# A change to a kernel

A Trainium2 kernel in raw Bass. Each change is traced through the code before it is run; then its result is given, and at the end why.

## The inputs

From the reference program:

~~~python
D_MODEL = 1024
BATCH = 1
SEQ = 1024
DEPTH = 1
CHUNK = 64
Q_BLOCK = 128
PLE_DIM = 256
D_FF = 4 * D_MODEL
EPS = 1e-6
GLA_HEADS = 4
GLA_DK = D_MODEL // 16
GLA_DV = D_MODEL // 8
GLA_GATE_RANK = 16
GLA_TAU = 16.0
GLA_WIDTH = GLA_HEADS * GLA_DV
MLA_HEADS = 8
MLA_NOPE = 64
MLA_ROPE = 32
MLA_V = 64
MLA_QK = MLA_NOPE + MLA_ROPE
MLA_Q_RANK = 256
MLA_KV_RANK = 128
MLA_WIDTH = MLA_HEADS * MLA_V
ROPE_THETA = 10000.0
D_MIX = GLA_WIDTH + MLA_WIDTH
IN_SPLITS = (GLA_HEADS * GLA_DK, GLA_HEADS * GLA_DK, GLA_WIDTH, GLA_GATE_RANK,
             GLA_WIDTH, MLA_Q_RANK, MLA_KV_RANK, MLA_ROPE)
D_IN = (GLA_HEADS * GLA_DK * 2 + GLA_WIDTH * 2 + GLA_GATE_RANK
        + MLA_Q_RANK + MLA_KV_RANK + MLA_ROPE)
CTX_LEN = 256
GRID_W = 64
N_MIXERS = 3
N_ATTN = (DEPTH + 2) // N_MIXERS
N_FNET = (DEPTH + 1) // N_MIXERS
N_RWKV = DEPTH // N_MIXERS
NORM_EPS = 1e-6
DA_HEADS = 8
DA_HEAD_DIM = D_MODEL // DA_HEADS // 2
ROPE_BASE = 10000.0
SUBLN_EPS = 1e-5
FN_GROUPS = 8
def setup_inputs(seed=0):
    out = dict(first_inputs(seed))
    for name, value in second_inputs(seed + 1).items():
        if name != "x":
            out[name + "_2"] = value
    return out
def setup_inputs(seed=0):
    import zlib
    import numpy as np
    out = dict(_drawn_inputs(seed))
    spreads = {}
    factors = {'gla_gate_b': 3.049,
     'mla_q_norm': 7.237,
     'mla_kv_norm': 3.843,
     'qk_norm_q': 6.832,
     'qk_norm_k': 6.745,
     'ple_norm': 4.795,
     'b_ple_gate': 4.874,
     'ctx_2': 8.0,
     'c_ctx_2': 7.507,
     'norm_gain_2': 8.0,
     'ada_b_2': 8.0,
     'final_gain_2': 7.722,
     'da_lam_q_2': 8.0,
     'da_lam_k_2': 8.0,
     'da_subln_gain_2': 22.15}
    for name, (base, spread) in spreads.items():
        noise = np.random.default_rng([zlib.crc32(name.encode()), seed]).standard_normal(out[name].shape)
        drawn = base * np.exp(spread * noise) if base else spread * noise
        out[name] = jnp.asarray(drawn.astype(out[name].dtype))
    for name, factor in factors.items():
        out[name] = (out[name] * factor).astype(out[name].dtype)
    return out
~~~

## The kernel

This version passes the check below. Parts that the changes do not touch are left out, as marked.

~~~python
from contextlib import ExitStack
import concourse.bass as bass
from concourse import mybir
F32 = mybir.dt.float32
F32R = mybir.dt.float32r
I32 = mybir.dt.int32
ALU = mybir.AluOpType
ACT = mybir.ActivationFunctionType
AX = mybir.AxisListType
P = 128
S = 1024
D = 1024
# ... lines 13 to 17 left out
CT = CTX // P
EPS = 1e-6
GH, GDK, GDV, GR = 4, 64, 128, 16
# ... lines 21 to 27 left out
class Chip:
# ... lines 29 to 32 left out
    def sb(self, name, shape, dt=F32, ctx=None):
        return (ctx or self.ctx).enter_context(self.nc.sbuf_tensor(name, shape, dt))
# ... lines 35 to 37 left out
    def banks(self, name, ctx, n=8):
        return [ctx.enter_context(self.nc.psum_tensor(f"{name}{i}", [P, NCOL], F32)) for i in range(n)]
# ... lines 40 to 64 left out
    c.minus_half = c.sb("minus_half", [P, 64])
# ... lines 66 to 81 left out
def norm_transpose(nc, chip, name, gain, bias=None, load=None, src=None, dst=None, tiles=TT):
    c = chip
    src = c.H if src is None else src
# ... lines 85 to 95 left out
        banks = c.banks(f"{name}_ps", ctx)
# ... lines 97 to 101 left out
        turned = c.sem(f"{name}_turned", ctx)
# ... lines 103 to 231 left out
def product(nc, out, terms, cols, last_inc=None, ready=None):
# ... lines 233 to 243 left out
def project_to_dram(nc, chip, name, groups):
    c = chip
    with ExitStack() as ctx:
# ... lines 247 to 249 left out
        banks = c.banks(f"{name}_ps", ctx)
# ... lines 251 to 284 left out
        def _(act):
# ... lines 286 to 291 left out
            for n, (g, o) in enumerate(outs):
                _, by_feature, _, func, scale = groups[g]
# ... lines 294 to 297 left out
                nc.scalar.activation(ring[:, n % RING, 0:width], banks[n % 8][:, 0:width], func,
                                     scale=scale(o)).then_inc(copied, 1)
# ... lines 300 to 313 left out
def latent_prepare(nc, chip, a, d):
# ... lines 315 to 318 left out
    with ExitStack() as ctx:
        sb = lambda n, s, dt=F32: c.sb("mp_" + n, s, dt, ctx=ctx)
# ... lines 321 to 347 left out
        banks = c.banks("mp_ps", ctx)
        loaded = sem("loaded")
        wloaded = sem("wloaded")
        act_step, dve_step, pool_step = sem("act_step"), sem("dve_step"), sem("pool_step")
# ... lines 352 to 358 left out
        roped, turned, hi_ready, lo_ready = sem("roped"), sem("turned"), sem("hi_ready"), sem("lo_ready")
# ... lines 360 to 365 left out
        def _(sp):
# ... lines 367 to 377 left out
            for t in range(TT):
# ... lines 379 to 381 left out
                for q in range(2):
                    sp.wait_ge(lo_ready, 4 * t + 2 * (q + 1))
                    cols = slice(t * P, (t + 1) * P)
# ... lines 385 to 391 left out
        def _(pool):
# ... lines 393 to 403 left out
            for t in range(TT):
# ... lines 405 to 409 left out
                nc.gpsimd.tensor_tensor(rsh[:, b], msh[:, b],
                                        c.minus_half[:, 0:16].rearrange("p (a b) -> p a b", a=2),
                                        ALU.pow).then_inc(head_rstd, 1)
        @block.scalar
        def _(act):
            for n, rows in enumerate(w_rows):
                act.wait_ge(wloaded, 16 * (n + 1))
                nc.scalar.activation(w_dst[n][0], w_f[:, 0, 0:rows.shape[1]], ACT.Copy).then_inc(w_hi_ready, 1)
# ... lines 418 to 429 left out
            for n in range(6):
# ... lines 431 to 433 left out
                nc.scalar.activation(cT_hi[:, j, h * NCOL:(h + 1) * NCOL], banks[n][:], ACT.Copy,
                                     scale=gc[:, j:j + 1]).then_inc(c_hi, 1)
            for t in range(TT):
# ... lines 437 to 450 left out
                for g in range(2):
                    nc.scalar.activation(v_hi[:, 4 * g:4 * g + 4, :],
                                         banks[2 + g][:].rearrange("p (h n) -> p h n", h=4)[:, :, MNOPE:],
                                         ACT.Copy).then_inc(v_hi_ready, 1)
                for m in range(4):
                    q, g = divmod(m, 2)
                    act.wait_ge(turned, 4 * t + m + 1)
                    if t:
                        act.wait_ge(q_out, 64 * t)
                    nc.scalar.activation(qk_hi[:, q, 4 * g:4 * g + 4, :],
                                         banks[4 + m][0:MQK].rearrange("p (h n) -> p h n", h=4),
                                         ACT.Copy).then_inc(hi_ready, 1)
        @block.vector
        def _(dve):
            steps = [0]
            def step(ins):
                steps[0] += 1
                ins.then_inc(dve_step, 1)
                dve.wait_ge(dve_step, steps[0])
# ... lines 470 to 506 left out
            for t in range(TT):
                b = t % 2
                dve.wait_ge(squares, 4 * t + 2)
                nc.vector.tensor_reduce(out=ssh[:, b, 0], in_=junk[:, 0:768].rearrange("p (h n) -> p h n", h=MH),
                                        op=ALU.add, axis=AX.X).then_inc(head_ss_q, 1)
                dve.wait_ge(squares, 4 * t + 4)
                step(nc.vector.tensor_reduce(out=ssh[:, b, 1], in_=junk[:, 0:512].rearrange("p (h n) -> p h n", h=MH),
                                             op=ALU.add, axis=AX.X))
                nc.vector.tensor_scalar(ssh[:, b, 1], ssh[:, b, 1], ss[:, 2, t:t + 1], None, ALU.add)\
                    .then_inc(head_ss, 1)
                dve.wait_ge(v_hi_ready, 2 * t + 2)
                for g in range(2):
                    last = nc.vector.tensor_tensor(
                        v_lo[:, 4 * g:4 * g + 4, :],
                        banks[2 + g][:].rearrange("p (h n) -> p h n", h=4)[:, :, MNOPE:],
                        v_hi[:, 4 * g:4 * g + 4, :].bitcast(F32), ALU.subtract)
# ... lines 523 to 525 left out
                for g in range(2):
                    hs = slice(4 * g, 4 * g + 4)
                    nc.vector.tensor_tensor(nrm[:, b, 0, hs], banks[g][:, 0:QW].rearrange("p (h n) -> p h n", h=4),
                                            rs[:, 0, hs].unsqueeze(2).to_broadcast([P, 4, MQK]), ALU.mult)\
                        .then_inc(dve_step, 1)
                    nc.vector.tensor_tensor(nrm[:, b, 1, hs, 0:MNOPE],
                                            banks[2 + g][:].rearrange("p (h n) -> p h n", h=4)[:, :, 0:MNOPE],
                                            rs[:, 1, hs].unsqueeze(2).to_broadcast([P, 4, MNOPE]), ALU.mult)\
                        .then_inc(dve_step, 1)
                steps[0] += 4
                step(nc.vector.tensor_tensor(nrm[:, b, 1, :, MNOPE:],
                                             zc[:, t, 400:432].unsqueeze(1).to_broadcast([P, MH, MROPE]),
                                             rs[:, 1].unsqueeze(2).to_broadcast([P, MH, MROPE]), ALU.mult))
                for q, g in ((0, gq), (1, gk)):
                    x = nrm[:, b, q]
                    step(nc.vector.tensor_tensor(x, x, g[:].unsqueeze(1).to_broadcast([P, MH, MQK]), ALU.mult))
# ... lines 542 to 544 left out
                    for m, (u, v) in enumerate(((x1, cs), (x2, sn), (x2, cs), (x1, sn))):
                        nc.vector.tensor_tensor(rop[:, b, m], u, v, ALU.mult).then_inc(dve_step, 1)
                    steps[0] += 4
                    dve.wait_ge(dve_step, steps[0])
                    nc.vector.tensor_tensor(x1, rop[:, b, 0], rop[:, b, 1], ALU.subtract).then_inc(roped, 1)
                    nc.vector.tensor_tensor(x2, rop[:, b, 2], rop[:, b, 3], ALU.add).then_inc(roped, 1)
                for m in range(4):
                    q, g = divmod(m, 2)
                    dve.wait_ge(hi_ready, 4 * t + m + 1)
                    nc.vector.tensor_tensor(qk_lo[:, q, 4 * g:4 * g + 4, :],
                                            banks[4 + m][0:MQK].rearrange("p (h n) -> p h n", h=4),
                                            qk_hi[:, q, 4 * g:4 * g + 4, :].bitcast(F32), ALU.subtract)\
                        .then_inc(lo_ready, 1)
        @block.tensor
        def _(pe):
            for t in range(TT):
                pe.wait_ge(c_scaled, 2 * t + 2)
                h, u = divmod(t, 4)
# ... lines 563 to 568 left out
            def up(t):
                tok = slice(t * P, (t + 1) * P)
# ... lines 571 to 573 left out
                for g in range(2):
                    product(nc, banks[g][:, 0:QW],
                            [((cT_hi[:, k, tok], cT_lo[:, k, tok]),
                              (wq_hi[:, k, g * QW:(g + 1) * QW], wq_lo[:, k, g * QW:(g + 1) * QW]))
                             for k in range(2)], QW)
                for g in range(2):
                    last = product(nc, banks[2 + g][:],
                                   [((cT_hi[:, 2, tok], cT_lo[:, 2, tok]),
                                     (wk_hi[:, g * KVW:(g + 1) * KVW], wk_lo[:, g * KVW:(g + 1) * KVW]))], KVW)
                last.then_inc(up_ready, 1)
            for t in range(TT):
                up(t)
                for q in range(2):
                    pe.wait_ge(roped, 4 * t + 2 * (q + 1))
                    for g in range(2):
                        if t:
                            pe.wait_ge(lo_ready, 4 * (t - 1) + 2 * q + g + 1)
                        for h in range(4):
                            last = nc.tensor.transpose(banks[4 + 2 * q + g][0:MQK, h * P:(h + 1) * P],
                                                       nrm[:, t % 2, q, 4 * g + h, :], c.ident[:])
                        last.then_inc(turned, 1)
def gated_linear_attention(nc, chip, a, d):
    c = chip
    CH = 4
    UT = CH * P
    UNITS = [(h, p) for h in range(TT // CH) for p in range(GH // 2)]
# ... lines 600 to 605 stand in the diff
        qT, kT = sb("qT", [P, 2, S]), sb("kT", [P, 2, S])
        v = c.H[:, 0:TT // 2, :].rearrange("p a (b n) -> p (a b) n", n=GH * GDV)
        gate = c.H[:, TT // 2:TT, :].rearrange("p a (b n) -> p (a b) n", n=GH * GDV)
        glow = sb("glow", [P, TT, GR])
        glowT = sb("glowT", [GR, S])
        w2 = sb("w2", [GR, 2 * P])
        gb = sb("gb", [P, 2])
        gain = sb("gain", [P, GDV])
        masks = sb("masks", [P, NQ, P])
        reset = sb("reset", [P, UT])
        low, mag, b = sb("low", [P, UT]), sb("mag", [P, UT]), sb("b", [P, UT])
        diff = sb("diff", [P, 2, UT])
        expo = sb("expo", [P, 2, UT])
        expn = sb("expn", [P, UT])
        qs = sb("qs", [P, 2, NQ + 1, UT])
        ks = sb("ks", [P, 2, NQ + 1, UT])
# ... lines 622 to 632 stand in the diff
        gl_turned, gl_ready, pre_ready = sem("gl_turned"), sem("gl_ready"), sem("pre_ready")
        act_step, dve_step, pool_step = sem("act_step"), sem("dve_step"), sem("pool_step")
        mag_ready, low_ready, ln_ready, b_ready = sem("mag_ready"), sem("low_ready"), sem("ln_ready"), sem("b_ready")
        diff_ready, exp_ready, q_used, k_used = sem("diff_ready"), sem("exp_ready"), sem("q_used"), sem("k_used")
        scored, mask_ready, st_ready, st_used = sem("scored"), sem("mask_ready"), sem("st_ready"), sem("st_used")
        kd_turned, kdt_ready, update_ready, state_ready = (
            sem("kd_turned"), sem("kdt_ready"), sem("update_ready"), sem("state_ready"))
        o_squared, o_summed, o_rstd, o_done = (
            sem("o_squared"), sem("o_summed"), sem("o_rstd"), sem("o_done"))
        turned, hi_ready, lo_ready = sem("turned"), sem("hi_ready"), sem("lo_ready")
        block = ctx.enter_context(nc.Block())
        @block.sync
        def _(sp):
            for place, src in (
                (glow[:], d["zc"][:, :, 0:GR].rearrange("t p n -> p t n")), (w2[:], a["gla_gate_w2"][0]),
                (gb[:], a["gla_gate_b"][0].rearrange("(k p) -> p k", p=P)), (masks[:], a["gla_masks"]),
                (gain[:], a["gla_out_norm"].to_broadcast([P, GDV])),
                (qT[:], d["gqk"][0:2].rearrange("k p s -> p k s")), (kT[:], d["gqk"][2:4].rearrange("k p s -> p k s")),
                (v, d["gv"].rearrange("t p n -> p t n")), (gate, d["gr"].rearrange("t p n -> p t n")),
            ):
                sp.dma_start(place, src).then_inc(loaded, 16)
        @block.gpsimd
        def _(pool):
            steps = [0]
            def step(ins):
                steps[0] += 1
                ins.then_inc(pool_step, 1)
                pool.wait_ge(pool_step, steps[0])
            step(nc.gpsimd.memset(reset[:], 1.0))
            nc.gpsimd.memset(reset[:].rearrange("p (c t) -> p c t", t=P)[:, :, 0:1], 0.0).then_inc(ready0, 1)
            nc.gpsimd.memset(state[:], 0.0).then_inc(ready0, 1)
            pool.wait_ge(loaded, 16 * 9)
            for t in range(TT):
                last = nc.gpsimd.tensor_tensor(gate[:, t].rearrange("p (h n) -> p h n", h=GH),
# ... lines 667 to 691 stand in the diff
            nc.scalar.activation(glowT[:, 0:NCOL], banks[0][0:GR, :], ACT.Copy).then_inc(gl_ready, 1)
            nc.scalar.activation(glowT[:, NCOL:S], banks[1][0:GR, :], ACT.Copy).then_inc(gl_ready, 1)
            steps = [0]
            def step(ins):
# ... lines 696 to 712 stand in the diff
                        act.wait_ge(k_used, 5 * u + 1)
                    elif u:
                        act.wait_ge(q_used, 5 * u)
# ... lines 716 to 737 stand in the diff
                nc.scalar.activation(o_sq[:], banks[3 + n % 2][:, 0:2 * GDV], ACT.Square).then_inc(o_squared, 1)
            def out(u):
                h, p = UNITS[u]
                for i in range(2):
# ... lines 742 to 754 stand in the diff
            def step(ins):
                steps[0] += 1
                ins.then_inc(dve_step, 1)
                dve.wait_ge(dve_step, steps[0])
            dve.wait_ge(loaded, 16 * 9)
            dve.wait_ge(ready0, 3)
            def difference(slot, block_len, ref, sign=1):
                bb = b[:].rearrange("p (n t) -> p n t", t=block_len)
                rr = bb[:, :, ref:ref + 1].to_broadcast([P, UT // block_len, block_len])
# ... lines 764 to 817 stand in the diff
                    rows, cols = slice(64 * hd, 64 * hd + 64), slice(GDV * hd, GDV * (hd + 1))
                    last = nc.vector.scalar_tensor_tensor(
                        out=state[rows, p, cols], in0=state[rows, p, cols], scalar=dec[rows, u % 2, i:i + 1],
# ... lines 821 to 835 stand in the diff
                h, p = UNITS[u]
                for i in range(2):
                    dve.wait_ge(hi_ready, 2 * u + i + 1)
# ... lines 839 to 851 stand in the diff
            for t in range(TT):
                last = nc.tensor.transpose(banks[t // 4][0:GR, (t % 4) * P:(t % 4 + 1) * P], glow[:, t, :], c.ident[:])
            last.then_inc(gl_turned, 1)
            pe.wait_ge(gl_ready, 2)
            pe.wait_ge(ready0, 2)
            def gates(u):
                h, p = UNITS[u]
                if u:
# ... lines 860 to 871 stand in the diff
                if n:
                    pe.wait_ge(kdt_ready, n)
                nc.tensor.transpose(banks[5][:, 0:P], ks[:, par, NQ, tok], c.ident[:]).then_inc(kd_turned, 1)
                for hd in range(2):
                    m = 2 * n + hd
                    rows = slice(64 * hd, 64 * hd + 64)
                    if m >= 2:
                        pe.wait_ge(st_ready, m - 1)
                    for lv in range(NQ):
                        last = nc.tensor.matmul(banks[1 + m % 2][:, lv * P:(lv + 1) * P], ks[rows, par, lv, tok],
# ... lines 882 to 891 stand in the diff
                nc.tensor.matmul(ob[:, 0:2 * GDV], qs[:, par, NQ, tok], state[:, p], start=True, stop=True,
                                 skip_group_check=True)
# ... lines 894 to 900 stand in the diff
            def out(u):
                pe.wait_ge(o_done, (u + 1) * CH)
                for hd in range(2):
# ... lines 904 to 919 stand in the diff
    HEADS_OUT = GH * GDV // P
    QT = S // P
    N = MH * QT
    first_chunk = []
    m = 0
    for n in range(N + 1):
        first_chunk.append(m)
        m += (n % QT) // 4 + 1
    with ExitStack() as ctx:
        sb = lambda n, s, dt=F32: c.sb("ma_" + n, s, dt, ctx=ctx)
        sem = lambda n: c.sem("ma_" + n, ctx)
# ... lines 931 to 940 left out
        mask = sb("mask", [1, 2, P], F32R)
        scores = [ctx.enter_context(nc.psum_tensor(f"ma_scores{i}", [P, S], F32)) for i in range(2)]
# ... lines 943 to 945 left out
        mask_ready, scored, max_ready, nb_ready, exp_ready = (
            sem("mask_ready"), sem("scored"), sem("max_ready"), sem("nb_ready"), sem("exp_ready"))
        inv_ready, diag_ready, turned, hi_ready, lo_ready = (
            sem("inv_ready"), sem("diag_ready"), sem("turned"), sem("hi_ready"), sem("lo_ready"))
# ... lines 950 to 954 left out
        def _(sp):
            sp.dma_start(c.H[:], a["x"][0].rearrange("(t p) n -> p t n", p=P)).then_inc(x_loaded, 16)
            for h in range(MH):
                if h >= 2:
                    sp.wait_ge(o_ready, 2 * (h - 1))
                for place, src in ((q_hi[:, h % 2], d["mqk_hi"][0, h]), (q_lo[:, h % 2], d["mqk_lo"][0, h]),
# ... lines 961 to 963 left out
                    sp.dma_start(place.bitcast(F32), src).then_inc(loaded[h % 2], 16)
# ... lines 965 to 972 left out
        def _(pe):
            pe.wait_ge(mask_ready, 4)
            def score(n):
                h, qt = divmod(n, QT)
# ... lines 977 to 979 left out
                if n >= 2:
                    pe.wait_ge(exp_ready, n - 1)
                q = slice(qt * P, (qt + 1) * P)
                keys = (qt + 1) * P
                for at in range(0, keys, NCOL):
                    end = min(at + NCOL, keys)
                    out = scores[n % 2][:, at:end]
# ... lines 987 to 989 left out
                last = nc.tensor.matmul(scores[n % 2][:, keys - P:keys], mask[:, 0], mask[:, 1], start=False,
                                        stop=True, skip_group_check=True)
                last.then_inc(scored, 1)
            def turn(n, i):
# ... lines 994 to 1002 left out
                last.then_inc(turned, 1)
            def values(m):
                h, half = divmod(m, 2)
# ... lines 1006 to 1030 left out
        def _(act):
            act.wait_ge(mask_ready, 3)
            nc.scalar.activation(mask[:], mask_f[:], ACT.Copy).then_inc(mask_ready, 1)
            def exp(n):
                keys = (n % QT + 1) * P
                act.wait_ge(nb_ready, n + 1)
                if n >= 3:
                    act.wait_ge(turned, first_chunk[n - 2])
                nc.scalar.activation(prob[:, n % 3, 0:keys], scores[n % 2][:, 0:keys], ACT.Exp, scale=SCALE,
                                     bias=nb[:, n % 2:n % 2 + 1], accum_out=sums[:, n % 2:n % 2 + 1])\
                    .then_inc(exp_ready, 1)
            def high(n):
                qt = n % QT
                q = slice((qt % 4) * P, (qt % 4 + 1) * P)
                for i in range(qt // 4 + 1):
                    m = first_chunk[n] + i
                    j, e = 4 * i, min(4 * i + 4, qt + 1)
                    act.wait_ge(turned, m + 1)
                    nc.scalar.activation(pT_hi[:, j:e, q],
                                         turn_bank[m % 3][:, 0:(e - j) * P].rearrange("p (j q) -> p j q", q=P),
                                         ACT.Copy).then_inc(hi_ready, 1)
            def out(m):
                h, half = divmod(m, 2)
                act.wait_ge(o_ready, m + 1)
                if m:
                    act.wait_ge(o_sum_ready, m)
                nc.scalar.activation(o_low[:], o_bank[0][MV:2 * MV, :], ACT.Copy).then_inc(o_low_ready, 1)
                act.wait_ge(o_sum_ready, m + 1)
                rows = slice(64 * (h % 2), 64 * (h % 2) + 64)
                nc.scalar.activation(c.Xhi[rows, HEADS_OUT + h // 2, half * NCOL:(half + 1) * NCOL], o_sum[:],
                                     ACT.Copy).then_inc(o_hi, 1)
# ... lines 1062 to 1071 left out
        def _(dve):
            def row_max(n):
                keys = (n % QT + 1) * P
# ... lines 1075 to 1080 left out
            def invert(n):
                i = slice(n % 2, n % 2 + 1)
                dve.wait_ge(exp_ready, n + 1)
# ... lines 1084 to 1086 left out
            def low(n):
                qt = n % QT
                q = slice((qt % 4) * P, (qt % 4 + 1) * P)
                for i in range(qt // 4 + 1):
# ... lines 1091 to 1093 left out
                    nc.vector.tensor_tensor(pT_lo[:, j:e, q],
                                            turn_bank[m % 3][:, 0:(e - j) * P].rearrange("p (j q) -> p j q", q=P),
                                            pT_hi[:, j:e, q].bitcast(F32), ALU.subtract).then_inc(lo_ready, 1)
            def out(m):
                h, half = divmod(m, 2)
                dve.wait_ge(o_low_ready, m + 1)
                if m:
                    dve.wait_ge(o_lo, m)
                nc.vector.tensor_tensor(o_sum[:], o_bank[0][0:MV, :], o_low[:], ALU.add).then_inc(o_sum_ready, 1)
                dve.wait_ge(o_hi, m + 1)
                rows = slice(64 * (h % 2), 64 * (h % 2) + 64)
                cols = slice(half * NCOL, (half + 1) * NCOL)
                nc.vector.tensor_tensor(c.Xlo[rows, HEADS_OUT + h // 2, cols], o_sum[:],
                                        c.Xhi[rows, HEADS_OUT + h // 2, cols].bitcast(F32), ALU.subtract)\
                    .then_inc(o_lo, 1)
# ... lines 1109 to 1122 left out
def project_into_residual(nc, chip, name, weights, gate=None):
    c = chip
    groups = [[weights[k * P:(k + 1) * P, n * NCOL:(n + 1) * NCOL] for k in range(KT)] for n in range(HALVES)]
    with ExitStack() as ctx:
# ... lines 1127 to 1132 left out
        part = c.sb(f"{name}_part", [P, 2, NCOL], ctx=ctx) if gate is not None else None
        banks = c.banks(f"{name}_ps", ctx)
# ... lines 1135 to 1149 left out
        def _(pe):
            for n, (g, t) in enumerate(outs):
                if n >= 8:
                    pe.wait_ge(added, n - 7)
                tok = slice(t * P, (t + 1) * P)
# ... lines 1155 to 1159 left out
        def _(dve):
            if gate is not None:
                dve.wait_ge(gate_loaded, 16)
            for n, (g, t) in enumerate(outs):
                cols = slice(g * NCOL, (g + 1) * NCOL)
                dve.wait_ge(result_ready, n + 1)
                src = banks[n % 8][:]
                if gate is not None:
                    nc.vector.tensor_tensor(part[:, n % 2], src, gate_sb[:, cols], ALU.mult).then_inc(gated, 1)
                    dve.wait_ge(gated, n + 1)
                    src = part[:, n % 2]
                nc.vector.tensor_tensor(c.H[:, t, cols], c.H[:, t, cols], src, ALU.add).then_inc(added, 1)
def mlp(nc, chip, a):
# ... lines 1173 to 1175 left out
    with ExitStack() as ctx:
        sb = lambda n, s, dt=F32: c.sb("mlp_" + n, s, dt, ctx=ctx)
# ... lines 1178 to 1241 left out
        def _(dve):
            for g in range(G):
# ... lines 1244 to 1253 left out
                for o in range(DOWN):
                    n = g * DOWN + o
                    t, half = divmod(o, HALVES)
                    cols = slice(half * NCOL, (half + 1) * NCOL)
# ... lines 1258 to 1261 left out
        def _(pe):
            for g in range(G):
# ... lines 1264 to 1273 left out
                for o in range(DOWN):
                    n = g * DOWN + o
                    t, half = divmod(o, HALVES)
                    tok = slice(t * P, (t + 1) * P)
# ... lines 1278 to 1286 left out
def ple(nc, chip, a):
# ... lines 1288 to 1291 left out
    for half in range(HALVES):
        cols = slice(half * NCOL, (half + 1) * NCOL)
        groups.append([proj[k * P:(k + 1) * P, cols] for k in range(PK)])
        groups.append([gate_w[k * P:(k + 1) * P, cols] for k in range(KT)])
    with ExitStack() as ctx:
        sb = lambda n, s, dt=F32: c.sb("ple_" + n, s, dt, ctx=ctx)
# ... lines 1298 to 1302 left out
        bias = sb("bias", [P, D])
        logit = sb("logit", [P, 2, NCOL])
        banks = c.banks("ple_ps", ctx)
        loaded, bias_loaded = [sem(f"loaded{i}") for i in range(2)], sem("bias_loaded")
        turned, hi_ready, lo_ready = sem("turned"), sem("hi_ready"), sem("lo_ready")
# ... lines 1308 to 1324 left out
        def _(pe):
# ... lines 1326 to 1333 left out
            for half in range(HALVES):
                for t in range(TT):
                    n = half * TT + t
                    tok = slice(t * P, (t + 1) * P)
# ... lines 1338 to 1385 left out
        sb = lambda n, s, dt=F32: c.sb("mod_" + n, s, dt, ctx=ctx)
# ... lines 1387 to 1392 left out
        banks = c.banks("mod_ps", ctx)
        cloaded, loaded = sem("cloaded"), [sem(f"loaded{i}") for i in range(2)]
        cond_ready, ones_ready, row_ps, row_ready, turned, wide_ready = (
            sem("cond_ready"), sem("ones_ready"), sem("row_ps"), sem("row_ready"), sem("turned"), sem("wide_ready"))
# ... lines 1397 to 1465 left out
        sb = lambda n, s, dt=F32: c.sb("dp_" + n, s, dt, ctx=ctx)
# ... lines 1467 to 1473 left out
        banks = c.banks("dp_ps", ctx, BANKS)
        turn = [ctx.enter_context(nc.psum_tensor(f"dp_turn{i}", [P, 2 * NCOL], F32)) for i in range(2)]
        loaded = sem("loaded")
        dve_step, doubled, roped, turned, hi_ready, lo_ready, stored = (
            sem("dve_step"), sem("doubled"), sem("roped"), sem("turned"), sem("hi_ready"), sem("lo_ready"), sem("stored"))
# ... lines 1479 to 1581 left out
            def step(ins):
                steps[0] += 1
                ins.then_inc(dve_step, 1)
                dve.wait_ge(dve_step, steps[0])
# ... lines 1586 to 1628 left out
def differential_attention(nc, chip, a, d):
    c = chip
    K = S + CTX
    KB = K // P
    QT = S // P
    N = DH * QT
    SCALE = DD ** -0.5
    CHUNKS = -(-KB // 4)
# ... lines 1637 to 1639 left out
        sb = lambda n, s, dt=F32: c.sb("da_" + n, s, dt, ctx=ctx)
# ... lines 1641 to 1651 left out
        scores = [ctx.enter_context(nc.psum_tensor(f"da_scores{i}", [P, 3 * NCOL], F32)) for i in range(2)]
# ... lines 1653 to 1656 left out
        scored, max_ready, nb_ready, exp_ready = sem("scored"), sem("max_ready"), sem("nb_ready"), sem("exp_ready")
        inv_ready, ratio_ready, diag_ready, prob_ready, rest_scaled, rest_ready = (
            sem(x) for x in ("inv_ready", "ratio_ready", "diag_ready", "prob_ready", "rest_scaled", "rest_ready"))
        turned, hi_ready, lo_ready = sem("turned"), sem("hi_ready"), sem("lo_ready")
# ... lines 1661 to 1754 left out
            def out(m):
                act.wait_ge(o_ready, m + 1)
                if m >= 2:
                    act.wait_ge(o_stored[m % 2], 16 * (m // 2))
                nc.scalar.activation(o_sb[:, m % 2], turn_bank[m % 2][:], ACT.Copy)\
                    .then_inc(o_copied, 1)
# ... lines 1761 to 1858 left out
        sb = lambda n, s, dt=F32: c.sb("hp_" + n, s, dt, ctx=ctx)
# ... lines 1860 to 1867 left out
        gate, part = sb("gate", [P, D]), sb("part", [P, NCOL])
        sum_bank = c.banks("hp_sum", ctx, 1)[0]
        wide_bank = c.banks("hp_wide", ctx, 2)
        banks = c.banks("hp_ps", ctx, BANKS)
# ... lines 1872 to 1928 left out
            def square(n):
                half, h = divmod(n, DH)
                act.wait_ge(o_loaded[h], 16 * (half + 1))
                if n >= 2:
                    act.wait_ge(summed, n - 1)
                nc.scalar.activation(sq[:, n % 2], o[:, h], ACT.Square).then_inc(squared, 1)
# ... lines 1935 to 2053 left out
        sb = lambda n, s, dt=F32: c.sb("fn_" + n, s, dt, ctx=ctx)
# ... lines 2055 to 2185 left out
~~~

## The check

Each version is built for the chip and then run in the instruction-level simulator with its race detector on. The run must end, and the outputs must be finite and agree with the reference within bounds. A version can fail by a data race, a semaphore race, a deadlock, NaN or inf, wrong values, a read of memory that it has not written, or a refusal by the build. The simulator fills memory that was never written with NaN and refuses most reads of bytes that still belong to an earlier tile.

## Change 1, to the kernel above

~~~diff
--- before.py
+++ after.py
@@ -600,6 +600,7 @@
     LEVELS = (64, 32, 16)
     TAU = 16.0
     NQ = len(LEVELS) + 1
+    CHUNKS = len(UNITS) * CH
     with ExitStack() as ctx:
         sb = lambda n, s, dt=F32: c.sb("gla_" + n, s, dt, ctx=ctx)
         sem = lambda n: c.sem("gla_" + n, ctx)
@@ -622,11 +623,11 @@
         dec = sb("dec", [P, 2, CH])
         state = sb("state", [P, 2, 2 * GDV])
         masked = sb("masked", [P, 2, NQ, P])
-        st = sb("st", [P, 2, P])
-        kdt = sb("kdt", [P, P])
+        st = sb("st", [P, 4, P])
+        kdt = sb("kdt", [P, 2, P])
         o_sq = sb("o_sq", [P, 2 * GDV])
-        o_ss, o_ms, o_rs = sb("o_ss", [P, 2]), sb("o_ms", [P, 2]), sb("o_rs", [P, 2])
-        on = sb("on", [P, CH, 2 * GDV])
+        o_ss, o_ms, o_rs = sb("o_ss", [P, 2]), sb("o_ms", [P, 2]), sb("o_rs", [P, 2, 2])
+        on = sb("on", [P, 2, CH, 2 * GDV])
         banks = c.banks("gla_ps", ctx)
         loaded = sem("loaded")
         ready0 = sem("ready0")
@@ -667,25 +668,28 @@
                                                gate[:, t].rearrange("p (h n) -> p h n", h=GH),
                                                gain[:].unsqueeze(1).to_broadcast([P, GH, GDV]), ALU.mult)
             last.then_inc(ready0, 1)
-            def prep(u):
+            def prep(u, part):
                 h, p = UNITS[u]
                 kk = kT[:, p, h * UT:(h + 1) * UT]
-                if u >= 2:
+                if u >= 2 and part == 1:
                     pool.wait_ge(st_used, 2 * CH * (u - 1))
-                for i, (slot, dst) in enumerate(((0, 0), (1, 1), (0, 2), (2, 3), (1, 4))):
-                    pool.wait_ge(exp_ready, 7 * u + (1, 2, 3, 5, 7)[i])
-                    src = expn[:] if slot == 2 else expo[:, slot]
+                for need, src, dst in ((), ((1, expo[:, 0], 0), (2, expo[:, 1], 1)), ((3, expo[:, 0], 2), (5, expn[:], 3)),
+                                       ((7, expo[:, 1], 4),))[part]:
+                    pool.wait_ge(exp_ready, 7 * u + need)
                     nc.gpsimd.tensor_tensor(ks[:, u % 2, dst], kk, src, ALU.mult).then_inc(k_used, 1)
             def chunk(n):
                 pool.wait_ge(o_summed, n + 1)
                 step(nc.gpsimd.tensor_scalar(o_ms[:], o_ss[:], 1.0 / GDV, EPS, ALU.mult, ALU.add))
-                nc.gpsimd.tensor_tensor(o_rs[:], o_ms[:], c.minus_half[:, 0:2], ALU.pow).then_inc(o_rstd, 1)
-            prep(0)
-            for u in range(len(UNITS)):
+                if n >= 2:
+                    pool.wait_ge(o_done, n - 1)
+                nc.gpsimd.tensor_tensor(o_rs[:, n % 2], o_ms[:], c.minus_half[:, 0:2], ALU.pow).then_inc(o_rstd, 1)
+            for i in range(CH):
+                prep(0, i)
+            for n in range(CHUNKS):
+                u, i = divmod(n, CH)
                 if u + 1 < len(UNITS):
-                    prep(u + 1)
-                for i in range(CH):
-                    chunk(u * CH + i)
+                    prep(u + 1, i)
+                chunk(n)
         @block.scalar
         def _(act):
             act.wait_ge(gl_turned, 1)
@@ -696,17 +700,17 @@
                 steps[0] += 1
                 ins.then_inc(act_step, 1)
                 act.wait_ge(act_step, steps[0])
-            def prep(u):
+            def prep(u, part):
                 h, p = UNITS[u]
-                act.wait_ge(pre_ready, u + 1)
-                if u:
-                    act.wait_ge(b_ready, u)
-                nc.scalar.activation(mag[:], banks[0][:], ACT.Abs, bias=gb[:, p:p + 1]).then_inc(mag_ready, 1)
-                act.wait_ge(mag_ready, u + 1)
-                step(nc.scalar.activation(mag[:], mag[:], ACT.Exp, scale=-1.0))
-                nc.scalar.activation(mag[:], mag[:], ACT.Ln, bias=1.0).then_inc(ln_ready, 1)
-                e = 7 * u
-                for i in range(3):
+                if part == 0:
+                    act.wait_ge(pre_ready, u + 1)
+                    if u:
+                        act.wait_ge(b_ready, u)
+                    nc.scalar.activation(mag[:], banks[0][:], ACT.Abs, bias=gb[:, p:p + 1]).then_inc(mag_ready, 1)
+                    act.wait_ge(mag_ready, u + 1)
+                    step(nc.scalar.activation(mag[:], mag[:], ACT.Exp, scale=-1.0))
+                    nc.scalar.activation(mag[:], mag[:], ACT.Ln, bias=1.0).then_inc(ln_ready, 1)
+                def level(i):
                     act.wait_ge(diff_ready, 5 * u + i + 1)
                     if i == 2:
                         act.wait_ge(q_used, 5 * u + 1)
@@ -716,22 +720,29 @@
                         act.wait_ge(k_used, 5 * u)
                     step(nc.scalar.activation(diff[:, i % 2], diff[:, i % 2], ACT.Abs))
                     nc.scalar.activation(expo[:, i % 2], diff[:, i % 2], ACT.Exp, scale=-1.0 / TAU).then_inc(exp_ready, 1)
-                act.wait_ge(diff_ready, 5 * u + 4)
-                act.wait_ge(q_used, 5 * u + 2)
-                act.wait_ge(k_used, 5 * u + 2)
-                nc.scalar.activation(expo[:, 1], diff[:, 1], ACT.Exp, scale=1.0 / TAU).then_inc(exp_ready, 1)
-                nc.scalar.activation(expn[:], diff[:, 1], ACT.Exp, scale=-1.0 / TAU).then_inc(exp_ready, 1)
-                act.wait_ge(q_used, 5 * u + 3)
-                act.wait_ge(k_used, 5 * u + 3)
-                nc.scalar.activation(expo[:, 0], b[:], ACT.Exp, scale=1.0 / TAU).then_inc(exp_ready, 1)
-                act.wait_ge(diff_ready, 5 * u + 5)
-                act.wait_ge(q_used, 5 * u + 4)
-                nc.scalar.activation(expo[:, 1], diff[:, 0], ACT.Exp, scale=1.0 / TAU).then_inc(exp_ready, 1)
-            def chunk(n):
+                if part == 1:
+                    level(0)
+                    level(1)
+                if part == 2:
+                    level(2)
+                    act.wait_ge(diff_ready, 5 * u + 4)
+                    act.wait_ge(q_used, 5 * u + 2)
+                    act.wait_ge(k_used, 5 * u + 2)
+                    nc.scalar.activation(expo[:, 1], diff[:, 1], ACT.Exp, scale=1.0 / TAU).then_inc(exp_ready, 1)
+                    nc.scalar.activation(expn[:], diff[:, 1], ACT.Exp, scale=-1.0 / TAU).then_inc(exp_ready, 1)
+                if part == 3:
+                    act.wait_ge(q_used, 5 * u + 3)
+                    act.wait_ge(k_used, 5 * u + 3)
+                    nc.scalar.activation(expo[:, 0], b[:], ACT.Exp, scale=1.0 / TAU).then_inc(exp_ready, 1)
+                    act.wait_ge(diff_ready, 5 * u + 5)
+                    act.wait_ge(q_used, 5 * u + 4)
+                    nc.scalar.activation(expo[:, 1], diff[:, 0], ACT.Exp, scale=1.0 / TAU).then_inc(exp_ready, 1)
+            def keys(n):
                 act.wait_ge(kd_turned, n + 1)
-                if n:
-                    act.wait_ge(update_ready, n)
-                nc.scalar.activation(kdt[:], banks[5][:, 0:P], ACT.Copy).then_inc(kdt_ready, 1)
+                if n >= 2:
+                    act.wait_ge(update_ready, n - 1)
+                nc.scalar.activation(kdt[:, n % 2], banks[5][:, 0:P], ACT.Copy).then_inc(kdt_ready, 1)
+            def square(n):
                 act.wait_ge(st_used, 2 * (n + 1))
                 if n:
                     act.wait_ge(o_summed, n)
@@ -742,13 +753,19 @@
                     act.wait_ge(turned, 2 * u + i + 1)
                     nc.scalar.activation(c.Xhi[:, 2 * p + i, h * UT:(h + 1) * UT], banks[7][:], ACT.Copy)\
                         .then_inc(hi_ready, 1)
-            prep(0)
-            for u in range(len(UNITS)):
+            for i in range(CH):
+                prep(0, i)
+            keys(0)
+            for n in range(CHUNKS):
+                u, i = divmod(n, CH)
                 if u + 1 < len(UNITS):
-                    prep(u + 1)
-                for i in range(CH):
-                    chunk(u * CH + i)
-                out(u)
+                    prep(u + 1, i)
+                if n + 1 < CHUNKS:
+                    keys(n + 1)
+                square(n)
+                if i == 1 and u:
+                    out(u - 1)
+            out(len(UNITS) - 1)
         @block.vector
         def _(dve):
             steps = [0]
@@ -764,54 +781,58 @@
                 o = diff[:, slot].rearrange("p (n t) -> p n t", t=block_len)
                 return nc.vector.tensor_tensor(o, bb, rr, ALU.subtract) if sign > 0 else \
                     nc.vector.tensor_tensor(o, rr, bb, ALU.subtract)
-            def prep(u):
+            def prep(u, part):
                 h, p = UNITS[u]
                 qq = qT[:, p, h * UT:(h + 1) * UT]
                 par = u % 2
-                dve.wait_ge(mag_ready, u + 1)
-                nc.vector.tensor_scalar(low[:], banks[0][:], gb[:, p:p + 1], 0.0, ALU.add, ALU.min)\
-                    .then_inc(low_ready, 1)
-                dve.wait_ge(low_ready, u + 1)
-                dve.wait_ge(ln_ready, u + 1)
-                step(nc.vector.tensor_tensor(low[:], low[:], mag[:], ALU.subtract))
-                if u:
-                    dve.wait_ge(exp_ready, 7 * u)
-                nc.vector.tensor_tensor_scan(b[:], reset[:], low[:], 0.0, ALU.mult, ALU.add).then_inc(b_ready, 1)
-                dve.wait_ge(b_ready, u + 1)
-                if u >= 2:
-                    dve.wait_ge(st_used, 2 * CH * (u - 1))
-                difference(0, 2 * LEVELS[0], LEVELS[0] - 1).then_inc(diff_ready, 1)
-                difference(1, 2 * LEVELS[1], LEVELS[1] - 1).then_inc(diff_ready, 1)
                 def decayed(i, need, src):
                     dve.wait_ge(exp_ready, 7 * u + need)
                     nc.vector.tensor_tensor(qs[:, par, i], qq, src, ALU.mult).then_inc(q_used, 1)
-                decayed(0, 1, expo[:, 0])
-                difference(0, 2 * LEVELS[2], LEVELS[2] - 1).then_inc(diff_ready, 1)
-                decayed(1, 2, expo[:, 1])
-                step(difference(1, 16, 7))
-                nc.vector.tensor_scalar(diff[:, 1], diff[:, 1], 80.0 * TAU, -80.0 * TAU, ALU.min, ALU.max)\
-                    .then_inc(diff_ready, 1)
-                decayed(2, 3, expo[:, 0])
-                difference(0, P, P - 1, -1).then_inc(diff_ready, 1)
-                decayed(3, 4, expo[:, 1])
-                dve.wait_ge(exp_ready, 7 * u + 6)
-                nc.vector.tensor_copy(dec[:, par], expo[:, 0].rearrange("p (c t) -> p c t", t=P)[:, :, P - 1])\
-                    .then_inc(dve_step, 1)
-                steps[0] += 1
-                decayed(4, 6, expo[:, 0])
-            def chunk(n):
-                u, i = divmod(n, CH)
-                h, p = UNITS[u]
-                t = h * CH + i
+                if part == 0:
+                    dve.wait_ge(mag_ready, u + 1)
+                    nc.vector.tensor_scalar(low[:], banks[0][:], gb[:, p:p + 1], 0.0, ALU.add, ALU.min)\
+                        .then_inc(low_ready, 1)
+                    dve.wait_ge(low_ready, u + 1)
+                    dve.wait_ge(ln_ready, u + 1)
+                    step(nc.vector.tensor_tensor(low[:], low[:], mag[:], ALU.subtract))
+                    if u:
+                        dve.wait_ge(exp_ready, 7 * u)
+                    nc.vector.tensor_tensor_scan(b[:], reset[:], low[:], 0.0, ALU.mult, ALU.add).then_inc(b_ready, 1)
+                    dve.wait_ge(b_ready, u + 1)
+                    if u >= 2:
+                        dve.wait_ge(st_used, 2 * CH * (u - 1))
+                    difference(0, 2 * LEVELS[0], LEVELS[0] - 1).then_inc(diff_ready, 1)
+                    difference(1, 2 * LEVELS[1], LEVELS[1] - 1).then_inc(diff_ready, 1)
+                if part == 1:
+                    decayed(0, 1, expo[:, 0])
+                    difference(0, 2 * LEVELS[2], LEVELS[2] - 1).then_inc(diff_ready, 1)
+                    decayed(1, 2, expo[:, 1])
+                    step(difference(1, 16, 7))
+                    nc.vector.tensor_scalar(diff[:, 1], diff[:, 1], 80.0 * TAU, -80.0 * TAU, ALU.min, ALU.max)\
+                        .then_inc(diff_ready, 1)
+                if part == 2:
+                    decayed(2, 3, expo[:, 0])
+                    difference(0, P, P - 1, -1).then_inc(diff_ready, 1)
+                if part == 3:
+                    decayed(3, 4, expo[:, 1])
+                    dve.wait_ge(exp_ready, 7 * u + 6)
+                    nc.vector.tensor_copy(dec[:, par], expo[:, 0].rearrange("p (c t) -> p c t", t=P)[:, :, P - 1])\
+                        .then_inc(dve_step, 1)
+                    steps[0] += 1
+                    decayed(4, 6, expo[:, 0])
+            def mask(n):
                 for hd in range(2):
                     m = 2 * n + hd
                     dve.wait_ge(scored, m + 1)
                     step(nc.vector.tensor_tensor(masked[:, m % 2].rearrange("p a b -> p (a b)"), banks[1 + m % 2][:],
                                                  masks[:].rearrange("p a b -> p (a b)"), ALU.mult))
-                    if m >= 2:
-                        dve.wait_ge(st_used, m - 1)
-                    nc.vector.tensor_reduce(out=st[:, m % 2], in_=masked[:, m % 2].rearrange("p a b -> p b a"),
+                    if m >= 4:
+                        dve.wait_ge(st_used, m - 3)
+                    nc.vector.tensor_reduce(out=st[:, m % 4], in_=masked[:, m % 2].rearrange("p a b -> p b a"),
                                             op=ALU.add, axis=AX.X).then_inc(st_ready, 1)
+            def advance(n):
+                u, i = divmod(n, CH)
+                h, p = UNITS[u]
                 dve.wait_ge(update_ready, n + 1)
                 dve.wait_ge(st_used, 2 * (n + 1))
                 for hd in range(2):
@@ -821,15 +842,21 @@
                         in1=banks[6][rows, cols], op0=ALU.mult, op1=ALU.add)
                 last.then_inc(state_ready, 1)
                 dve.wait_ge(o_squared, n + 1)
+                if n:
+                    dve.wait_ge(o_rstd, n)
                 nc.vector.tensor_reduce(out=o_ss[:], in_=o_sq[:].rearrange("p (h n) -> p h n", h=2), op=ALU.add,
                                         axis=AX.X).then_inc(o_summed, 1)
+            def finish(n):
+                u, i = divmod(n, CH)
+                h, p = UNITS[u]
+                t = h * CH + i
                 dve.wait_ge(o_rstd, n + 1)
-                if i == 0 and u:
-                    dve.wait_ge(turned, 2 * u)
+                if i == 0 and u >= 2:
+                    dve.wait_ge(turned, 2 * (u - 1))
                 for hd in range(2):
                     cols = slice(GDV * hd, GDV * (hd + 1))
                     last = nc.vector.scalar_tensor_tensor(
-                        out=on[:, i, cols], in0=banks[3 + n % 2][:, cols], scalar=o_rs[:, hd:hd + 1],
+                        out=on[:, u % 2, i, cols], in0=banks[3 + n % 2][:, cols], scalar=o_rs[:, n % 2, hd:hd + 1],
                         in1=gate[:, t, (2 * p + hd) * GDV:(2 * p + hd + 1) * GDV], op0=ALU.mult, op1=ALU.mult)
                 last.then_inc(o_done, 1)
             def out(u):
@@ -839,13 +866,22 @@
                     nc.vector.tensor_tensor(c.Xlo[:, 2 * p + i, h * UT:(h + 1) * UT], banks[7][:],
                                             c.Xhi[:, 2 * p + i, h * UT:(h + 1) * UT].bitcast(F32), ALU.subtract)\
                         .then_inc(lo_ready, 1)
-            prep(0)
-            for u in range(len(UNITS)):
+            for i in range(CH):
+                prep(0, i)
+            mask(0)
+            for n in range(CHUNKS):
+                u, i = divmod(n, CH)
                 if u + 1 < len(UNITS):
-                    prep(u + 1)
-                for i in range(CH):
-                    chunk(u * CH + i)
-                out(u)
+                    prep(u + 1, i)
+                if n + 1 < CHUNKS:
+                    mask(n + 1)
+                if n:
+                    finish(n - 1)
+                advance(n)
+                if i == 1 and u:
+                    out(u - 1)
+            finish(CHUNKS - 1)
+            out(len(UNITS) - 1)
         @block.tensor
         def _(pe):
             pe.wait_ge(loaded, 16 * 9)
@@ -860,12 +896,10 @@
                     pe.wait_ge(low_ready, u)
                 nc.tensor.matmul(banks[0][:], w2[:, p * P:(p + 1) * P], glowT[:, h * UT:(h + 1) * UT],
                                  start=True, stop=True).then_inc(pre_ready, 1)
-            def chunk(n):
+            def scores(n):
                 u, i = divmod(n, CH)
-                h, p = UNITS[u]
-                t, par = h * CH + i, u % 2
+                par = u % 2
                 tok = slice(i * P, (i + 1) * P)
-                vv = v[:, t, 2 * p * GDV:(2 * p + 2) * GDV]
                 if i == 0:
                     pe.wait_ge(q_used, 5 * (u + 1))
                     pe.wait_ge(k_used, 5 * (u + 1))
@@ -882,10 +916,17 @@
                                                 qs[rows, par, lv, tok], start=(lv == 0), stop=True,
                                                 skip_group_check=True)
                     last.then_inc(scored, 1)
+            def outputs(n):
+                u, i = divmod(n, CH)
+                h, p = UNITS[u]
+                t, par = h * CH + i, u % 2
+                tok = slice(i * P, (i + 1) * P)
+                vv = v[:, t, 2 * p * GDV:(2 * p + 2) * GDV]
                 pe.wait_ge(kdt_ready, n + 1)
                 if n:
                     pe.wait_ge(state_ready, n)
-                nc.tensor.matmul(banks[6][:, 0:2 * GDV], kdt[:], vv, start=True, stop=True).then_inc(update_ready, 1)
+                nc.tensor.matmul(banks[6][:, 0:2 * GDV], kdt[:, n % 2], vv, start=True, stop=True)\
+                    .then_inc(update_ready, 1)
                 if n >= 2:
                     pe.wait_ge(o_done, n - 1)
                 ob = banks[3 + n % 2]
@@ -894,7 +935,7 @@
                 for hd in range(2):
                     m = 2 * n + hd
                     pe.wait_ge(st_ready, m + 1)
-                    last = nc.tensor.matmul(ob[:, GDV * hd:GDV * (hd + 1)], st[:, m % 2],
+                    last = nc.tensor.matmul(ob[:, GDV * hd:GDV * (hd + 1)], st[:, m % 4],
                                             vv[:, GDV * hd:GDV * (hd + 1)], start=False, stop=True,
                                             skip_group_check=True)
                     last.then_inc(st_used, 1)
@@ -904,16 +945,24 @@
                     if 2 * u + hd:
                         pe.wait_ge(lo_ready, 2 * u + hd)
                     for i in range(CH):
-                        last = nc.tensor.transpose(banks[7][:, i * P:(i + 1) * P], on[:, i, GDV * hd:GDV * (hd + 1)],
+                        last = nc.tensor.transpose(banks[7][:, i * P:(i + 1) * P], on[:, u % 2, i, GDV * hd:GDV * (hd + 1)],
                                                    c.ident[:])
                     last.then_inc(turned, 1)
             gates(0)
-            for u in range(len(UNITS)):
-                if u + 1 < len(UNITS):
+            scores(0)
+            for n in range(CHUNKS):
+                u, i = divmod(n, CH)
+                if i == 0 and u + 1 < len(UNITS):
                     gates(u + 1)
-                for i in range(CH):
-                    chunk(u * CH + i)
-                out(u)
+                if i == 3 or n + 1 == CHUNKS:
+                    outputs(n)
+                if n + 1 < CHUNKS:
+                    scores(n + 1)
+                if i != 3:
+                    outputs(n)
+                if i == 1 and u:
+                    out(u - 1)
+            out(len(UNITS) - 1)
 def latent_attention(nc, chip, a, d):
     c = chip
     SCALE = MQK ** -0.5
~~~

### Trace

1. The hunks in order.
   - `CHUNKS = len(UNITS) * CH`: TT=8 and CH=4 give 4 units and 16 chunks.
   - `st` grows to 4 slots, `kdt` to 2, `o_rs` to [P,2,2], `on` to [P,2,CH,256].
   - Pool: `prep(u, part)` is split in four; `chunk` gains an `o_done` wait and writes `o_rs[:, n % 2]`.
   - Scalar: `prep` is split; `chunk` becomes `keys` (kdt, bank 5) and `square` (banks 3/4); `out` moves one unit later.
   - Vector: `prep` is split; `chunk` becomes `mask` (banks 1/2, `st`), `advance` (bank 6, `state`, `o_ss`) and `finish` (`on`, banks 3/4).
   - Tensor: `chunk` becomes `scores` and `outputs`; scores run one chunk ahead except across i == 3; `out` is delayed.

2. Space. In KiB per partition: qT+kT 16, glow 0.5, glowT 4, w2 1, gain 0.5, masks 2, reset 2, low/mag/b 6, diff 4, expo 4, expn 2, qs 20, ks 20, state 2, masked 4, st 2, kdt 1, o_sq 1, on 8, a few tens of bytes besides: about 100. H, Xhi and Xlo at 32 each, if all three are [P,8,1024], make about 196. The Trainium skill's SBUF page puts roughly 208 usable. Growth is about 5.5. The remaining resident tensors are in left-out lines; the printed ones leave about 11 KiB.

3. Pool parts. The old pairs were (need, source, dst) = (1,expo0,0), (2,expo1,1), (3,expo0,2), (5,expn,3), (7,expo1,4). The new tuple has `()` for part 0, then the same five in the same order. The `st_used` wait sits in part 1, before the first write to `ks`. For u=2 it asks 8, meaning chunks 0..3 are all output, so slot 0 of ks is free.

4. Scalar and Vector parts in unit 1. Vector part 0 produces diff_ready 6, 7. Scalar part 1 produces exp_ready 8, 9. Vector part 1 waits for 8 before rewriting diff 0, and for 9 before diff 1, giving diff_ready 8, 9. Scalar part 2 needs q_used 6, 7 and k_used 6, 7, from Vector part 1 and Pool part 1; it gives exp_ready 10, 11, 12. Vector part 2 waits for 10, then writes diff 0, giving diff_ready 10. Scalar part 3 needs q_used 8 and k_used 8, both from part 2, and gives exp_ready 13. For 14 it needs q_used 9, made by `decayed(3, 4, ...)`, the first line of Vector part 3, which needs only exp_ready 11. No circle inside prep.

5. Could slicing prep between chunks close a circle at the start? Tensor: gates(0), scores(0), gates(1), scores(1), outputs(0). Scalar's keys(0) needs kd_turned 1, from scores(0). Vector's mask(0) needs scored 1 and 2. gates(1) waits low_ready 1, from prep(0,0). scores(1) needs kdt_ready 1 and st_ready 1, 2, both available. outputs(0) needs st_ready 2. Scalar then does prep(1,0), keys(1), square(0), with st_used 2. Vector does prep(1,0), mask(1), advance(0), with o_squared 1. Pool chunk(0) gets o_summed 1. The first trip completes.

6. A middle trip, n=2. Vector: prep(1,2), mask(3), finish(1), advance(2). mask(3), m=6, asks st_used 3; m=7 asks 4, both from outputs(1). finish(1) asks o_rstd 2, from Pool chunk(1), which needed o_summed 2. Tensor's scores(3) asks st_ready 5, 6, from mask(2); outputs(2) asks o_done 1, from finish(0) in trip 1. Pool chunk(2) asks o_done 1 likewise. Closed.

7. The unit boundary, n=3. scores(4) asks q_used 10 and k_used 10. Does anything needed for those stand behind scores(4)? Vector runs prep(1,3) before mask(4); Scalar runs prep(1,3) before keys(4); Pool runs prep(1,3) after chunk(2), which needs o_summed 3, so advance(2), so square(2), so outputs(2): all earlier on their queues. outputs(3) precedes scores(4) and needs kdt_ready 4, state_ready 3, o_done 2 and st_ready 8, from keys(3), advance(2), finish(1) and mask(3). At n=4 Vector's prep(2,0) asks st_used 8, which outputs(3) has supplied. It also needs mag_ready 3, from Scalar after gates(2), and Tensor reaches gates(2) once scores(4) is issued. No circle.

8. The delayed `out`. At n=5 Tensor runs scores(6), outputs(5), out(0). out(0) asks o_done 4, from finish(3) in Vector trip 4. Its second half asks lo_ready 1, so Vector must reach out(0) past advance(5), which needs update_ready 6, st_used 12 and o_squared 6. outputs(5) stands before out(0) on Tensor, and square(5) before out(0) on Scalar; keys(6) needs kd_turned 7 from scores(6), also before. Bank 7 then alternates turned, hi_ready, lo_ready as before.

9. Slot reuse in `st`. Slot m%4 is rewritten after `dve.wait_ge(st_used, m - 3)`, so the reader of m-4 has finished. `masked[:, m % 2]` has no direct wait, but scored m+1 follows the tensor wait `st_ready, m - 1`, which is the reduce of m-2. That also guards banks 1 and 2. `kdt`: keys(n) waits update_ready n-1, the matmul of chunk n-2. Bank 5: the transpose of n waits kdt_ready n.

10. `o_rs` and `o_ss`. Pow of chunk n waits o_done n-1, i.e. finish(n-2), the last reader of that slot. The `o_ss` reduce waits `o_rstd, n`, so Pool has read chunk n-1's sums; the same edge orders `o_ms`, whose rewrite follows o_summed n+1. `o_sq` is rewritten after o_summed n. The operand `o_rs[:, n % 2, hd:hd + 1]` is [P,1], legal as a per-partition scalar.

11. Banks 3 and 4. The PSUM page of the Trainium skill makes any two engines in one bank and quadrant at once a collision. During finish(n-1) Scalar may square chunk n, in the other bank. outputs(n) waits o_done n-1, and finish(n-2) itself followed square(n-2) through o_squared, o_summed and o_rstd. Bank 6 is rewritten after state_ready n. Bank 0 is guarded by mag_ready and low_ready as before.

12. `state` and `dec`. advance(n) waits st_used 2(n+1), after outputs(n) read state; outputs(n+1) waits state_ready n+1. Vector reading its own state is ordered through Tensor's wait and update_ready. The dec copy of unit u+1 increments dve_step without a wait, yet mask(n+1) begins with a `step` whose target includes it, before any advance of that unit. It lands in the slot of unit u-1, last read at advance(4u-1), three trips earlier and followed by state_ready, update_ready and scored chains.

13. `on`. finish with i == 0, u >= 2 waits turned 2(u-1), which is out(u-2) complete: for u=2, finish(8) in trip 9 asks 2, met by out(0) in trip 5. Tensor's out(u) waits o_done 4(u+1). qs of unit u+1 replaces unit u-1 after st_used 8u.

14. Last trips. n=15: outputs(15) runs once through `i == 3`, no scores. Vector: finish(14), advance(15), finish(15), out(3). Pool ends with chunk(15), asking o_done 14 from finish(13). out runs for 0, 1, 2 in the loop and 3 after it, on all three engines.

15. Weighing. No circle, unordered reuse or changed arithmetic was found. The riskiest access is the `st` write one chunk ahead, closed by `dve.wait_ge(st_used, m - 3)`; the riskiest order is the unit boundary. The forecast is a pass; the residual doubt is the unseen resident SBUF.

Verdict before the run: it passes the check (chance of passing: 92 in 100).

### Result

The version passed the check.

## Why change 1 passed

A near version deadlocked:

~~~text
DeadlockException: Deadlock detected!
simulate(): machine quiescent with 46 timeline(s) still parked — deadlock:
  core 0 I-2755: parked on SemWait { wait: SyncWait { sync_type: semaphore, id: 185, ant_name: Some("gla_o_summed"), wait_mode: sem_ge_imm, wait_value: Some(6), wait_reg: None }, receive_overhead_ns: 35 }
  core 0 I-2956: parked on SemWait { wait: SyncWait { sync_type: semaphore, id: 188, ant_name: Some("gla_turned"), wait_mode: sem_ge_imm, wait_value: Some(2), wait_reg: None }, receive_overhead_ns: 8 }
[cut]
~~~

From that version to this one:

~~~diff
--- before.py
+++ after.py
@@ -628,5 +628,5 @@
         o_sq = sb("o_sq", [P, 2 * GDV])
         o_ss, o_ms, o_rs = sb("o_ss", [P, 2]), sb("o_ms", [P, 2]), sb("o_rs", [P, 2, 2])
-        on = sb("on", [P, CH, 2 * GDV])
+        on = sb("on", [P, 2, CH, 2 * GDV])
         banks = c.banks("gla_ps", ctx)
         loaded = sem("loaded")
@@ -852,10 +852,10 @@
                 t = h * CH + i
                 dve.wait_ge(o_rstd, n + 1)
-                if i == 0 and u:
-                    dve.wait_ge(turned, 2 * u)
+                if i == 0 and u >= 2:
+                    dve.wait_ge(turned, 2 * (u - 1))
                 for hd in range(2):
                     cols = slice(GDV * hd, GDV * (hd + 1))
                     last = nc.vector.scalar_tensor_tensor(
-                        out=on[:, i, cols], in0=banks[3 + n % 2][:, cols], scalar=o_rs[:, n % 2, hd:hd + 1],
+                        out=on[:, u % 2, i, cols], in0=banks[3 + n % 2][:, cols], scalar=o_rs[:, n % 2, hd:hd + 1],
                         in1=gate[:, t, (2 * p + hd) * GDV:(2 * p + hd + 1) * GDV], op0=ALU.mult, op1=ALU.mult)
                 last.then_inc(o_done, 1)
@@ -946,5 +946,5 @@
                         pe.wait_ge(lo_ready, 2 * u + hd)
                     for i in range(CH):
-                        last = nc.tensor.transpose(banks[7][:, i * P:(i + 1) * P], on[:, i, GDV * hd:GDV * (hd + 1)],
+                        last = nc.tensor.transpose(banks[7][:, i * P:(i + 1) * P], on[:, u % 2, i, GDV * hd:GDV * (hd + 1)],
                                                    c.ident[:])
                     last.then_inc(turned, 1)
~~~

The riskiest place is the one-unit delay of `out` on Tensor, Scalar and Vector, combined with reuse of `on`. In trip n=5 Vector runs `finish(4)`, `advance(5)`, then `out(0)`. With the condition `if i == 0 and u >= 2`, `finish(4)` (u=1) has no `turned` wait. It writes slot 1 of `on` while slot 0 still feeds Tensor's `out(0)`. The first reuse of slot 0 is `finish(8)` in trip 9. It waits for `turned` 2, which trip 5 has supplied.

The near version had one slot and `if i == 0 and u:` with `dve.wait_ge(turned, 2 * u)`, so `finish(4)` waited for `turned` 2. Tensor's first half of `out(0)` gives only 1. Its second half waits `pe.wait_ge(lo_ready, 2 * u + hd)`, value 1, and that increment comes from Vector's `out(0)`, queued behind `finish(4)`. That is a circle.

The message shows `gla_turned` at 2, likely Vector's `finish(4)` or Scalar's `out(0)`; both would park on that value. It also shows `gla_o_summed` at 6, likely Pool's `chunk(5)`, because `advance(5)` never issued.

The rule comes from the code: a queue runs its waits in order, so a wait must not need an increment that stands later on the same queue. The second slot lets the wait move back a unit without overwriting unread data.

On a chip. No chip run of this version is shown, and a pass in the simulator leaves that open.

The trace in hindsight. Steps 8 and 13 together decided it. Step 8 lists what precedes Vector's `out(0)` but leaves out `finish(4)`, where the near version stuck; step 13 traces the `turned` wait correctly for u=2 but does not say why u=1 must have none. Step 15 then ranks other places as riskiest.

Step 12 is false at "three trips earlier": the `dec` copy is in trip 4u+3 and the last read in trip 4u-1, four trips.

Step 2 is loose at "leave about 11 KiB": 208 - 196 is 12, less 72 bytes of small tensors and 256 bytes of `c.minus_half`, so about 11.7. Its total also rested on left-out shapes and resident tensors; the passed build settles that doubt. The run also settles the circle questions of steps 4 to 8 in the simulator.

To carry over. When a stage is delayed by one unit on several in-order queues, check each reuse wait on its buffer: the increment it needs must not depend on work queued later on the waiting engine. If it does, see whether a second slot lets the wait name an older unit.
